# A change to a kernel

A Trainium2 kernel in Tile. Each change is traced through the code before it is run; then its result is given, and at the end why.

## The inputs

From the reference program:

~~~python
D_MODEL = 1024
BATCH = 1
SEQ = 512
DEPTH = 4
N_MIXERS = 3
GRID_W = 64
EPS = 1e-6
CONV_WIDTH = 31
NAT_HEADS = 16
NAT_HEAD_DIM = D_MODEL // NAT_HEADS
NAT_MAX_KH = 8
NAT_KW = 16
RET_HEADS = 4
RET_KEY_DIM = D_MODEL // RET_HEADS
RET_VAL_DIM = 2 * RET_KEY_DIM
RET_CHUNK = 128
RET_ROPE_BASE = 10000.0
FFN_DIM = ((8 * D_MODEL // 3 + 127) // 128) * 128
FFN_CONV_WIDTH = 3
N_CONV_LAYERS = (DEPTH + 2) // 3
N_NAT_LAYERS = (DEPTH + 1) // 3
N_RET_LAYERS = DEPTH // 3
kernel_name = 'hybrid_conv_nat_retention_encoder'
_drawn_inputs = setup_inputs
def setup_inputs(seed: int = 0) -> dict:
    key = jax.random.key(seed)
    ks = iter(jax.random.split(key, 32))
    f32 = jnp.float32
    D = D_MODEL
    def nrm(shape, scale):
        return jax.random.normal(next(ks), shape, f32) * scale
    def gain(shape):
        return 1.0 + nrm(shape, 0.02)
    ret_in = 2 * RET_HEADS * RET_KEY_DIM + 2 * RET_HEADS * RET_VAL_DIM
    hv = RET_HEADS * RET_VAL_DIM
    decay_base = 5.0 + jnp.arange(RET_HEADS, dtype=f32)
    return {
        'x': nrm((BATCH, SEQ, D), 1.0),
        'norm1_g': gain((DEPTH, D)),
        'norm2_g': gain((DEPTH, D)),
        'conv_w_in': nrm((N_CONV_LAYERS, D, 2 * D), D ** -0.5),
        'conv_b_in': nrm((N_CONV_LAYERS, 2 * D), 0.02),
        'conv_dw_w': nrm((N_CONV_LAYERS, CONV_WIDTH, D), CONV_WIDTH ** -0.5),
        'conv_dw_b': nrm((N_CONV_LAYERS, D), 0.02),
        'conv_ln_g': gain((N_CONV_LAYERS, D)),
        'conv_ln_b': nrm((N_CONV_LAYERS, D), 0.02),
        'conv_w_out': nrm((N_CONV_LAYERS, D, D), D ** -0.5),
        'nat_w_qkv': nrm((N_NAT_LAYERS, D, 3 * D), D ** -0.5),
        'nat_q_norm_g': gain((N_NAT_LAYERS, NAT_HEAD_DIM)),
        'nat_k_norm_g': gain((N_NAT_LAYERS, NAT_HEAD_DIM)),
        'nat_rpb': nrm((N_NAT_LAYERS, NAT_HEADS, 2 * NAT_MAX_KH - 1, 2 * NAT_KW - 1), 0.02),
        'nat_w_out': nrm((N_NAT_LAYERS, D, D), D ** -0.5),
        'ret_w_in': nrm((N_RET_LAYERS, D, ret_in), D ** -0.5),
        'ret_log2_inv_decay': decay_base[None, None, :] + nrm((N_RET_LAYERS, 2, RET_HEADS), 0.1),
        'ret_gn_g': gain((N_RET_LAYERS, hv)),
        'ret_w_out': nrm((N_RET_LAYERS, hv, D), hv ** -0.5),
        'ffn_w_up': nrm((DEPTH, D, 2 * FFN_DIM), D ** -0.5),
        'ffn_dw_w': nrm((DEPTH, FFN_CONV_WIDTH, 2 * FFN_DIM), FFN_CONV_WIDTH ** -0.5),
        'ffn_dw_b': nrm((DEPTH, 2 * FFN_DIM), 0.02),
        'ffn_w_down': nrm((DEPTH, FFN_DIM, D), FFN_DIM ** -0.5),
    }
def setup_inputs(seed=0):
    import zlib
    import numpy as np
    out = dict(_drawn_inputs(seed))
    spreads = {}
    factors = {'nat_q_norm_g': 8.0, 'nat_k_norm_g': 8.0, 'nat_rpb': 8.0, 'ret_gn_g': 6.624}
    for name, (base, spread) in spreads.items():
        noise = np.random.default_rng([zlib.crc32(name.encode()), seed]).standard_normal(out[name].shape)
        drawn = base * np.exp(spread * noise) if base else spread * noise
        out[name] = __import__('jax').numpy.asarray(drawn.astype(out[name].dtype))
    for name, factor in factors.items():
        out[name] = (out[name] * factor).astype(out[name].dtype)
    return out
~~~

## The kernel

This version passes the check below. Parts that the changes do not touch are left out, as marked.

~~~python
from contextlib import ExitStack, contextmanager
import concourse.bass as bass
import concourse.tile as tile
from concourse import mybir
from concourse.masks import make_identity
from concourse._compat import with_exitstack
F32 = mybir.dt.float32
F32R = mybir.dt.float32r
I32 = mybir.dt.int32
AF = mybir.ActivationFunctionType
ALU = mybir.AluOpType
AX = mybir.AxisListType
MUL, ADD, SUB = ALU.mult, ALU.add, ALU.subtract
PSUM = bass.MemoryType.PSUM
P = 128
T = 512
D = 1024
KD = D // P
DEPTH = 4
EPS = 1e-6
CW = 31
FT = 22
FC = 3
NH = 16
HD = 64
RH = 4
DTAB = 896
COLS = {}
_n = 0
for _name, _w in (
    ("n1g", 32), ("n2g", 32), ("cbin", 32), ("clg", 16), ("clb", 16), ("qg", 1), ("kg", 1), ("gng", 16), ("logd", 8),
    ("fdw", 4 * 44 * FC), ("fdb", 4 * 44), ("cwd", 2 * CW), ("cbd", 2),
):
    COLS[_name] = _n
    _n += _w
NPAR = _n
STAGES = None
PRE = True
HV = {0: (0, 256), 2: (256, 512), 4: (512, 1024)}
PF = (0,)
S2 = (2, 4, 2, 2)
GS = 2
NQK = 1
RW = "tile"
QL = 136
SH = 4
NA = 9
NPS = (3, 5)
NTMP = 3
NE = 3
NO = 5
NBM = 2
NORM = "D"
NORDER = "p0 a0 p1 a1 p2 w0 a2 p3 a3 w1 w2 w3".split()
NRAW = 2
HPO = 100000
NQZ = 2
BNG = ((0, 16, 16), (16, 28, 24), (28, 30, 30), (30, 31, 31), (31, 32, 32))
NWARM = 13
CD = 6
CORDER = (CD, 0, 1, 2, 3, 4, 5, 7)
CTAPS = (0, 3, 5, 5, 5, 5, 5, 3, 0, 0)
@with_exitstack
def tile_trunk(
    ctx: ExitStack,
    tc: tile.TileContext,
    xT, par, cos, sin, nmask, rel,
    cw_in, cdw, cdb, cw_out, nat_qkv, rpb, nat_out,
    ret_qk, ret_v, ret_g, ret_out, f_up, f_down,
    out,
):
    nc = tc.nc
    const = ctx.enter_context(tc.tile_pool(name="const", bufs=1))
    wraw = ctx.enter_context(tc.tile_pool(name="wraw", bufs=NRAW))
    whi = ctx.enter_context(tc.tile_pool(name="whi", bufs=3))
    wlo = ctx.enter_context(tc.tile_pool(name="wlo", bufs=3))
    small = ctx.enter_context(tc.tile_pool(name="small", bufs=6))
    uid = [0]
    def nm(s):
        uid[0] += 1
        return f"{s}{uid[0]}"
    cur = {}
    def stage_pools(st, tmps, na, nb):
        cur["t"] = st.enter_context(tc.tile_pool(name=nm("tmp"), bufs=tmps, reuse_waits=RW))
        cur["a"] = st.enter_context(tc.tile_pool(name=nm("psa"), bufs=na, space=PSUM, reuse_waits=RW))
        cur["b"] = cur["a"] if nb == 0 else st.enter_context(
            tc.tile_pool(name=nm("psb"), bufs=nb, space=PSUM, reuse_waits=RW))
    psa, psb = "a", "b"
    def bank(which):
        return cur[which].tile([P, T], F32, tag="ps", name=nm("ps"))
    def t512(dt=F32):
        return cur["t"].tile([P, T], dt, tag="t", name=nm("t"))
    def sm(w, dt=F32):
        if w <= 4:
            return small.tile([P, 4], dt, tag="s4", name=nm("sm"), bufs=24)[:, :w]
        if w <= 8:
            return small.tile([P, 8], dt, tag="s8", name=nm("sm"), bufs=8)[:, :w]
        return small.tile([P, 16], dt, tag="s16", name=nm("sm"), bufs=16)[:, :w]
    ident = const.tile([P, P], F32, tag="ident", name="ident")
    make_identity(nc, ident)
    zero = const.tile([P, 1], F32, tag="zero", name="zero")
    nc.vector.memset(zero, 0.0)
    epst = const.tile([P, 1], F32, tag="eps", name="epst")
    nc.vector.memset(epst, EPS)
    x = [const.tile([P, T], F32, tag=f"x{k}", name=f"x{k}") for k in range(KD)]
    xhi = [const.tile([P, T], F32R, tag=f"xh{k}", name=f"xh{k}") for k in range(KD)]
    xlo = [const.tile([P, T], F32R, tag=f"xl{k}", name=f"xl{k}") for k in range(KD)]
    pt = const.tile([P, NPAR], F32, tag="par", name="par")
    png = const.tile([P, 64], F32, tag="png", name="png")
    nc.scalar.dma_start(png, par[:, :64])
    def pc(name, i=0, w=1):
        c = COLS[name] + i
        if c < 64:
            return png[:, c:c + w]
        return pt[:, c:c + w]
    rstd_bc = const.tile([P, T], F32, tag="rbc", name="rstd_bc")
    sqacc = const.tile([P, T], F32, tag="sqacc", name="sqacc")
    rstd_col = const.tile([P, 4], F32, tag="rcol", name="rstd_col")
    def hp():
        return tc.high_priority(None if HPO < 0 else HPO) if HPO else ExitStack()
    def load_raw(src, n):
        raw = wraw.tile([P, D], F32, tag="wr", name=nm("wr"))
        nc.sync.dma_start(raw[:, :n], src)
        return raw
    def load_w(src, n, eng=nc.vector):
        return split_w(load_raw(src, n), n, eng)
    def split_w(raw, n, eng):
        hi = whi.tile([P, D], F32R, tag="wh", name=nm("wh"))
        lo = wlo.tile([P, D], F32R, tag="wl", name=nm("wl"))
        nc.scalar.copy(hi[:, :n], raw[:, :n])
        eng.tensor_tensor(lo[:, :n], raw[:, :n], hi[:, :n].bitcast(F32), SUB)
        return hi, lo
    def mm3(o, wh, wl, ah, al, first, last):
        nc.tensor.matmul(o, wh, ah, start=first, stop=False)
        nc.tensor.matmul(o, wh, al, start=False, stop=False)
        nc.tensor.matmul(o, wl, ah, start=False, stop=last)
    def mm3s(o, wh, wl, ah, al, first, last):
        nc.tensor.matmul(o, ah, wh, start=first, stop=False)
        nc.tensor.matmul(o, ah, wl, start=False, stop=False)
        nc.tensor.matmul(o, al, wh, start=False, stop=last)
    def split(src, hi, lo, n=None):
        state["cast"] = nc.scalar.copy(hi, src)
        return nc.vector.tensor_tensor(lo, src, hi.bitcast(F32), SUB)
# ... lines 144 to 156 left out
    def rsqrt_act(var, w):
        v, q, y, a, r = sm(w), sm(w), sm(w), sm(w), sm(w)
        nc.vector.tensor_scalar(v, var, EPS, None, ADD)
        nc.scalar.activation(q, var, AF.Sqrt, bias=epst)
        state["sqrt"] = nc.scalar.activation(sm(1), q[:, :1], AF.Silu)
        nc.vector.reciprocal(y, q)
        nc.vector.scalar_tensor_tensor(a, y, -0.5, y, MUL, MUL)
        nc.vector.tensor_tensor(a, a, v, MUL)
        nc.vector.scalar_tensor_tensor(r, a, 1.5, y, ADD, MUL)
        return r
    def colsum(acc, ps):
        for b in range(4):
            nc.tensor.transpose(ps[:, b * P:(b + 1) * P], acc[:, b * P:(b + 1) * P], ident)
        c = sm(4)
        nc.vector.tensor_reduce(c, ps.rearrange("p (b f) -> p b f", b=4), AX.X, ADD)
        return c
    def bcast(col, ps):
        for b in range(4):
            nc.tensor.transpose(
                ps[:, b * P:(b + 1) * P], col[:, b:b + 1].broadcast_to([P, P]), ident)
    state = {"late": [], "squares": []}
    @contextmanager
    def behind(*names):
        with ExitStack() as st:
            for n in names:
                st.enter_context(tc.issue_after(state[n].ins))
            yield
    def prep(k, gname, gi, perm=False, square=True, late=0):
# ... lines 185 to 192 left out
        def low():
            nc.vector.scalar_tensor_tensor(ol, src, g, oh.bitcast(F32), MUL, SUB)
# ... lines 195 to 198 left out
        if late == 2:
            state["squares"].append(lambda: squares(k, src, perm, wait=True))
        elif square:
            squares(k, src, perm)
    def squares(k, src, perm=False, eng=nc.gpsimd, wait=False):
        sq = t512() if k else sqacc
        nc.scalar.activation(sq.rearrange("p (c r) -> p r c", r=8) if perm else sq, src, AF.Square)
        if k == 0 and wait:
            state["wait"] = nc.gpsimd.tensor_copy(sm(1), xlo[KD - 1][:, :1].bitcast(F32))
        if k:
            with tc.issue_after(state["wait"].ins) if wait else ExitStack():
                eng.tensor_tensor(sqacc, sq, sqacc, ADD)
    def stats1(ps=None):
        ps = bank(psb) if ps is None else ps
        c = colsum(sqacc, ps)
        v = sm(4)
        nc.vector.tensor_scalar(v, c, 1.0 / D, EPS, MUL, ADD)
        r = rsqrt(v, 4)
        nc.vector.tensor_copy(rstd_col, r)
    def stats2():
        ps = bank(psb)
        bcast(rstd_col, ps)
        nc.scalar.copy(rstd_bc, ps)
    def residual(k, ps, perm=False):
        if perm:
            state["res"] = nc.vector.tensor_tensor(
                x[k].rearrange("p (r c) -> p r c", r=8),
                ps.rearrange("p (c r) -> p r c", r=8),
                x[k].rearrange("p (r c) -> p r c", r=8), ADD)
        else:
            nc.vector.tensor_tensor(x[k], ps, x[k], ADD)
    def ffn(l, after):
        with ExitStack() as st:
            stage_pools(st, 9, 8, 0)
            hp = st.enter_context(tc.tile_pool(name=nm("ffn"), bufs=1, reuse_waits=RW))
            hh, hl = [], []
            def up(n):
                c = n // 2 + FT * (n % 2)
                ps = bank(psa)
                wh, wl = load_w(f_up[l, c], D, nc.gpsimd if n in PF else nc.vector)
                for k in range(KD):
                    s = slice(k * P, (k + 1) * P)
                    mm3(ps, wh[:, s], wl[:, s], xhi[k], xlo[k], k == 0, k == KD - 1)
                if n == 3 and l == 1:
                    stats1(state["spare"])
                if n == S2[l]:
                    stats2()
                return ps
            def mid(j, pv, pg):
# ... lines 248 to 262 left out
                hi = hp.tile([P, T], F32R, tag=f"hh{j}", name=nm("hh"))
                lo = hp.tile([P, T], F32R, tag=f"hl{j}", name=nm("hl"))
# ... lines 265 to 267 left out
            def up_first():
# ... lines 269 to 291 left out
                else:
                    state["spare"] = spare
                return pss
            ups, done = up_first(), 0
            for n in range(1, 2 * FT):
                if n > 1:
                    ups.append(up(n))
                while n >= S2[l] and done < len(ups) // 2:
                    mid(done, ups[2 * done], ups[2 * done + 1])
                    done += 1
            for o in range(KD):
                ps = bank(psa if o % 2 == 0 else psb)
                ws = {}
                for k0, kn in ((0, 8), (8, 7), (15, 7)):
                    w = load_w(f_down[l, o, :, k0 * P:(k0 + kn) * P], kn * P)
                    for i in range(kn):
                        ws[k0 + i] = [t[:, i * P:(i + 1) * P] for t in w]
                if l == DEPTH - 1 and o == KD - 1:
                    for c in (slice(0, 256), slice(256, 512)):
                        for k in range(FT):
                            mm3(ps[:, c], *ws[k], hh[k][:, c], hl[k][:, c], k == 0, k == FT - 1)
                        nc.vector.tensor_tensor(x[o][:, c], ps[:, c], x[o][:, c], ADD)
                        store(o, c)
                else:
                    for k in range(FT):
                        mm3(ps, *ws[k], hh[k], hl[k], k == 0, k == FT - 1)
                    residual(o, ps)
                    after(o)
    def conv(j, after):
        with ExitStack() as st:
            stage_pools(st, 9, 4, 4)
            cp = st.enter_context(tc.tile_pool(name=nm("cv"), bufs=1, reuse_waits=RW))
            y = cp.tile([P, SH, D], F32, tag="y", name=nm("y"))
            bias = cp.tile([P, D], F32, tag="bias", name=nm("bias"))
            early = kind == "conv" and j == 0 and bool(first)
            if not early:
                nc.scalar.dma_start(bias, cdb[j])
            bst = cp.tile([P, SH, len(BNG), 6], F32, tag="bst", name=nm("bst"))
            with ExitStack() as s2:
                up = s2.enter_context(tc.tile_pool(name=nm("cvu"), bufs=1, reuse_waits=RW))
                dp = s2.enter_context(tc.tile_pool(name=nm("cvd"), bufs=2, reuse_waits=RW))
                us = [up.tile([P, SH, QL], F32, tag=f"u{i}", name=nm("u")) for i in range(2)]
                ud = up.tile([P, T + CW - 1], F32, tag="ud", name=nm("ud"))
                yd = up.tile([P, T], F32, tag="yd", name=nm("yd"))
                nc.vector.memset(ud[:, :CW // 2], 0.0)
                nc.vector.memset(ud[:, T + CW // 2:], 0.0)
                for u in us:
                    nc.vector.memset(u[:, :, :4], 0.0)
                    nc.vector.memset(u[:, :, QL - 4:], 0.0)
                def after_squares(ap):
                    nc.vector.tensor_copy(ap, sqacc[:, :1])
                def front(m):
                    where = psb if early and m == CD else psa
                    pa, pg = bank(where), bank(where)
                    ws = state.pop("first", None) if m == CD else None
                    if ws:
                        for k in range(KD):
                            s = slice(k * P, (k + 1) * P)
                            for ps, (wh, wl) in zip((pa, pg), ws):
                                mm3(ps, wh[:, s], wl[:, s], xhi[k], xlo[k], k == 0, k == KD - 1)
                        after_squares(bias[:, :1])
                        nc.scalar.dma_start(bias, cdb[j])
                        stats1()
                        stats2()
                    else:
                        for (ps, c) in ((pg, m + 8), (pa, m)):
                            wh, wl = load_w(cw_in[j, c], D)
                            for k in range(KD):
                                s = slice(k * P, (k + 1) * P)
                                mm3(ps, wh[:, s], wl[:, s], xhi[k], xlo[k], k == 0, k == KD - 1)
                            if m == CD:
                                stats2() if c == m else stats1()
                    ta, tg = t512(), t512()
                    nc.vector.tensor_tensor(tg, pg, rstd_bc, MUL)
                    nc.scalar.activation(tg, tg, AF.Sigmoid, bias=pc("cbin", j * 16 + 8 + m))
                    nc.vector.tensor_tensor(ta, pa, rstd_bc, MUL)
                    if m == CD:
                        nc.vector.scalar_tensor_tensor(
                            ud[:, CW // 2:CW // 2 + T], ta, pc("cbin", j * 16 + m), tg, ADD, MUL)
                        return None
                    u = us[m % 2]
                    state["u"] = nc.vector.scalar_tensor_tensor(
                        u[:, :, 4:4 + P], ta.rearrange("p (q s) -> p s q", s=SH),
                        pc("cbin", j * 16 + m), tg.rearrange("p (q s) -> p s q", s=SH), ADD, MUL)
                    xf = dp.tile([P, 4, QL], F32, tag="xf", name=nm("xf"))
                    for b in range(4):
                        nc.gpsimd.dma_start(xf[:, b, :], u[32 * b:32 * b + 32])
                    X = dp.tile([P, 4, 2, QL], F32R, tag="X", name=nm("X"), bufs=3)
                    split(xf, X[:, :, 0, :], X[:, :, 1, :])
                    return X
                def direct(k0, k1):
                    for k in range(k0, k1):
                        w = pc("cwd", j * CW + k)
                        if k == 0:
                            nc.vector.tensor_scalar(yd, ud[:, :T], w, pc("cbd", j), MUL, ADD)
                        else:
                            nc.vector.scalar_tensor_tensor(yd, ud[:, k:k + T], w, yd, MUL, ADD)
                    if k0 < k1 == CW:
                        ps = bank(psb)
                        yr = yd.rearrange("p (q r) -> p r q", r=SH)
                        for r in range(SH):
                            nc.tensor.transpose(ps[:, r * P:(r + 1) * P], yr[:, r], ident)
                        nc.scalar.copy(y[:, :, CD * P:(CD + 1) * P],
                                       ps.rearrange("p (r c) -> p r c", r=SH))
                def taps(m, X, half):
                    last = m == 7 and half == 1
                    pss = [bank(psb) for _ in range(2 if last else 1)]
                    for i in range(2):
                        ps = pss[-1] if i else pss[0]
                        b = half * 2 + i
                        raw = dp.tile([P, NA, P], F32, tag="wraw", name=nm("wraw"), bufs=5)
                        if early and m * 4 + b < 5:
                            after_squares(raw[:, 0, :1])
                        nc.sync.dma_start(raw.rearrange("p a n -> p (a n)"), cdw[j, m * 4 + b])
                        W = dp.tile([P, NA, 2, P], F32R, tag="W", name=nm("W"), bufs=3)
                        with tc.issue_after(state["u"].ins) if early and m * 4 + b < 5 else ExitStack():
                            split(raw, W[:, :, 0, :], W[:, :, 1, :])
                        o = ps[:, i * 256:(i + 1) * 256]
                        for a in range(NA):
                            nc.tensor.matmul(o, X[:, b, 0, a:a + P],
                                             W[:, a].rearrange("p h n -> p (h n)"),
                                             start=a == 0, stop=False)
                            mm = nc.tensor.matmul(o[:, :P], X[:, b, 1, a:a + P], W[:, a, 0, :],
                                                  start=False, stop=a == NA - 1)
                    c0 = m * P + half * 64
                    pvs = [q.rearrange("p (b h r c) -> p h r b c", b=2, h=2, r=SH) for q in pss]
                    t = t512()[:, :256].rearrange("p (r b c) -> p r b c", r=SH, b=2)
                    bb = bias[:, c0:c0 + 64].rearrange("p (b c) -> p b c", b=2)
                    yv = y[:, :, c0:c0 + 64].rearrange("p r (b c) -> p r b c", b=2)
                    for b in (slice(0, 1), slice(1, 2)) if last else (slice(0, 2),):
                        nb = b.stop - b.start
                        pv = pvs[-1] if b.start else pvs[0]
                        nc.vector.tensor_tensor(
                            t[:, :, b], pv[:, 1, :, b],
                            bb[:, b].unsqueeze(1).broadcast_to([P, SH, nb, 32]), ADD)
                        nc.vector.tensor_tensor(yv[:, :, b], pv[:, 0, :, b], t[:, :, b], ADD)
                        c1 = m * 4 + half * 2 + b.stop
                        for n, (a0, a1, at) in enumerate(BNG):
                            if c1 == at:
                                for r in range(SH):
                                    nc.vector.bn_stats(bst[:, r, n, :], y[:, r, a0 * 32:a1 * 32])
                    if last:
                        wp = bank(psa)
                        with tc.issue_after(mm.ins):
                            for _ in range(NWARM):
                                nc.tensor.matmul(wp, xhi[0][:, :P], xhi[0], start=True, stop=True)
                        with tc.issue_after(state["cast"].ins):
                            nc.scalar.activation(sm(1), zero, AF.Sqrt)
                fr, done = {}, 0
                for n in range(10):
                    if n < 8:
                        fr[n] = front(CORDER[n])
                    direct(done, done + CTAPS[n])
                    done += CTAPS[n]
                    if n >= 3:
                        taps(CORDER[n - 2], fr[n - 2], 1)
                    if 2 <= n <= 8:
                        taps(CORDER[n - 1], fr[n - 1], 0)
            mv = sm(8)
            for r in range(SH):
                nc.vector.bn_aggr(mv[:, 2 * r:2 * r + 2], bst[:, r])
            rs = rsqrt_act(mv.rearrange("p (b t) -> p b t", t=2)[:, :, 1], 4)
            sp = st.enter_context(tc.tile_pool(name=nm("cvs"), bufs=1, reuse_waits=RW))
            sh = [sp.tile([P, T], F32R, tag=f"sh{k}", name=nm("sh")) for k in range(8)]
            sl = [sp.tile([P, T], F32R, tag=f"sl{k}", name=nm("sl")) for k in range(8)]
            def norm(k):
                c = slice(k * P, (k + 1) * P)
                halves = (slice(0, 256), slice(256, 512)) if k == 0 else (slice(0, T),)
                tps = [bank(psb) for _ in halves]
                t = sp.tile([P, T], F32, tag="yn", name=nm("yn"), bufs=4)
                with behind(f"norm{k - 2}") if k > 1 else ExitStack():
                    for r in range(SH):
                        q = slice(r * P, (r + 1) * P)
                        nc.vector.tensor_scalar(t[:, q], y[:, r, c], mv[:, 2 * r:2 * r + 1],
                                                rs[:, r:r + 1], SUB, MUL)
                        nc.tensor.transpose(tps[r * len(halves) // SH][:, q], t[:, q], ident)
                for h, tp in zip(halves, tps):
                    with behind("cast") if k or h.start else ExitStack():
                        nc.scalar.activation(t[:, h], tp[:, h], AF.Silu, bias=pc("clb", j * 8 + k),
                                             scale=pc("clg", j * 8 + k))
                    state["norm"] = state[f"norm{k}"] = split(t[:, h], sh[k][:, h], sl[k][:, h])
                state[f"cast{k}"] = state["cast"]
            def out_mm(ps, w, k, c=slice(0, T)):
                s = slice(k * P, (k + 1) * P)
                mm3(ps[:, c], w[0][:, s], w[1][:, s], sh[k][:, c], sl[k][:, c],
                    k == 0 and c.start == 0, k == 7)
            def finish(o, ps):
                xv = x[o].rearrange("p (q r) -> p r q", r=SH)
                nc.vector.tensor_tensor(xv, ps.rearrange("p (r q) -> p r q", r=SH), xv, ADD)
                after(o)
# ... lines 482 to 492 left out
            for o in range(2, 8):
                ps = bank(psa)
                if o in (3, 4):
                    w = tuple(sp.tile([P, D], F32R, tag=f"w{o}{i}", name=nm("wx")) for i in range(2))
# ... lines 497 to 503 left out
    def nat(after):
        PER = 4
        with ExitStack() as st:
            stage_pools(st, NTMP, *NPS)
            np1 = st.enter_context(tc.tile_pool(name=nm("nat"), bufs=1, reuse_waits=RW))
            np2 = st.enter_context(tc.tile_pool(name=nm("nat2"), bufs=2, reuse_waits=RW))
            mask = np1.tile([P, 3, 256], F32, tag="mask", name=nm("mask"))
            nc.scalar.dma_start(mask, nmask.rearrange("p (v k) -> p v k", v=3))
            kstart = (0, 64, 192, 256)
            qzs = [[np1.tile([P, 2, T], F32R, tag=f"qz{n}{i}", name=nm("qz")) for i in range(2)]
                   for n in range(NQZ)]
            zz = np1.tile([P, 1], F32, tag="zz", name=nm("zz"))
# ... lines 516 to 534 left out
            def proj(g):
                qk = np2.tile([P, 2, 4, 256], F32, tag="qk", name=nm("qk"), bufs=NQK)
                for part in range(2):
                    pss = part_proj(g, part)
                    with hp():
                        ss = np2.tile([P, 16], F32, tag="ss", name=nm("ss"))
# ... lines 541 to 563 left out
                va = np2.tile([P, 4, 2, 256], F32R, tag="va", name=nm("va"))
                vs = np2.tile([P, 3, 2, 256], F32R, tag="vs", name=nm("vs"))
# ... lines 566 to 576 left out
            def att_prep(g, pi, qk):
                qz = qzs[(2 * g + pi) % NQZ]
                kh = np2.tile([P, T], F32R, tag="kh", name=nm("kh"))
                kl = np2.tile([P, T], F32R, tag="kl", name=nm("kl"))
# ... lines 581 to 596 left out
            def att_pair(g, pi, qz, kh, kl, va, vs):
                hi = np1.tile([P, T], F32R, tag="oh", name=nm("oh"), bufs=NO)
                lo = np1.tile([P, T], F32R, tag="ol", name=nm("ol"), bufs=NO)
                bms = []
                for i2 in range(2):
                    W = np2.tile([P, 384], F32, tag="W", name=nm("W"))
                    nc.sync.dma_start(W, wd[g * PER + pi * 2 + i2])
                    bm = np1.tile([P, 3, 256], F32, tag="bm", name=nm("bm"), bufs=NBM)
# ... lines 605 to 615 left out
            def att_step(pi, i2, pr, qz, kh, kl, bm, va, vs):
                hh = pi * 2 + i2
                S = bank(psb)
# ... lines 619 to 624 left out
                e = np1.tile([P, T], F32, tag="e", name=nm("e"), bufs=NE)
# ... lines 626 to 643 left out
                ph = np2.tile([P, T], F32R, tag="ph", name=nm("ph"))
                pl = np2.tile([P, T], F32R, tag="pl", name=nm("pl"))
# ... lines 646 to 656 left out
            def att(g, qk, va, vs):
                if PRE:
                    pre = [att_prep(g, pi, qk) for pi in range(2)]
                    return [att_pair(g, pi, *pre[pi], va, vs) for pi in range(2)]
                return [att_pair(g, pi, *att_prep(g, pi, qk), va, vs) for pi in range(2)]
            def wout(g, ohl):
                for o4 in range(2):
                    wh, wl = load_w(nat_out[g, o4], D)
                    for oi in range(4):
                        o = o4 * 4 + oi
                        ps = bank(psa)
                        for k in range(2):
                            s = slice((oi * 2 + k) * P, (oi * 2 + k + 1) * P)
                            mm3(ps, wh[:, s], wl[:, s], ohl[k][0], ohl[k][1], k == 0, k == 1)
                        residual(o, ps, perm=True)
                        if g == 3:
                            after(o)
# ... lines 674 to 682 left out
    def log_gamma(rp):
        def sm(w, dt=F32):
            return rp.tile([P, 8], dt, tag="lgt", name=nm("lgt"), bufs=8)
# ... lines 686 to 729 left out
    def ret(after):
        with ExitStack() as st:
            stage_pools(st, 9, 4, 4)
            rp = st.enter_context(tc.tile_pool(name=nm("ret"), bufs=1, reuse_waits=RW))
            for n in ("z", "s", "s2", "ser", "w", "m", "ln"):
                lg[n] = rp.tile([P, 8], F32, tag="lg" + n, name=nm("lg"))
            lgam = log_gamma(rp)
            cs = rp.tile([P, T], F32, tag="cs", name=nm("cs"))
            sn = rp.tile([P, T], F32, tag="sn", name=nm("sn"))
            nc.scalar.dma_start(cs, cos)
            nc.scalar.dma_start(sn, sin)
            rl = rp.tile([P, DTAB], F32, tag="rel", name=nm("rel"))
            nc.scalar.dma_start(rl, rel)
            def table(h):
                tb = rp.tile([P, DTAB], F32, tag="dt", name=nm("dt"))
                t2 = rp.tile([P, DTAB], F32, tag="dt2", name=nm("dt2"))
                nc.vector.tensor_scalar(tb, rl, 0.0, lgam[:, h:h + 1], ALU.max, MUL)
                nc.vector.tensor_scalar(t2, rl, 0.0, lgam[:, 4 + h:5 + h], ALU.min, MUL)
                nc.vector.tensor_tensor(tb, tb, t2, SUB)
                nc.scalar.activation(tb, tb, AF.Exp)
                return tb
            def qkproj(h):
                res = []
                for part in range(2):
# ... lines 754 to 773 left out
                    for i in range(2):
                        hi = rp.tile([P, T], F32R, tag=f"qk{part}{i}h", name=nm("qkh"))
                        lo = rp.tile([P, T], F32R, tag=f"qk{part}{i}l", name=nm("qkl"))
# ... lines 777 to 779 left out
            def vproj(h):
# ... lines 781 to 791 left out
                for tb in range(4):
                    hi = rp.tile([P, T], F32R, tag=f"v{tb}h", name=nm("vh"))
                    lo = rp.tile([P, T], F32R, tag=f"v{tb}l", name=nm("vl"))
# ... lines 795 to 799 left out
            def scores(h, qk, tb):
                aa = []
                for a in range(4):
# ... lines 803 to 811 left out
                    hi = rp.tile([P, T], F32R, tag=f"a{a}h", name=nm("ah"))
                    lo = rp.tile([P, T], F32R, tag=f"a{a}l", name=nm("al"))
# ... lines 814 to 816 left out
            def gproj(h, i0, i1):
                gs = []
                for i in range(i0, i1):
# ... lines 820 to 826 left out
                    gt = rp.tile([P, T], F32, tag=f"g{i}", name=nm("g"))
# ... lines 828 to 830 left out
            def av(h, aa, vv):
                oo = []
                for ib in range(4):
# ... lines 834 to 838 left out
                    bs = small.tile([P, 6], F32, tag="bs", name=nm("bs"))
                    nc.vector.bn_stats(bs, ps)
                    mv = small.tile([P, 2], F32, tag="mv", name=nm("mv"))
# ... lines 842 to 845 left out
                    o = rp.tile([P, T], F32, tag=f"o{ib}", name=nm("o"))
# ... lines 847 to 849 left out
            def gate(h, oo, gs, e0, e1):
                yy = []
                for e in range(e0, e1):
# ... lines 853 to 859 left out
                    hi = rp.tile([P, T], F32R, tag=tag + "h", name=nm("yh"))
                    lo = rp.tile([P, T], F32R, tag=tag + "l", name=nm("yl"))
# ... lines 862 to 864 left out
            def wout(h, yy):
                for o2 in range(4):
                    wh, wl = load_w(ret_out[h, o2], D)
                    for oi in range(2):
                        ps = bank(psa)
                        for e in range(4):
                            s = slice((oi * 4 + e) * P, (oi * 4 + e + 1) * P)
                            mm3(ps, wh[:, s], wl[:, s], yy[e][0], yy[e][1], e == 0, e == 3)
                        residual(o2 * 2 + oi, ps)
            def part(ps, w, yy, oi, first, last):
                for e in range(4):
                    s = slice((oi * 4 + e) * P, (oi * 4 + e + 1) * P)
                    mm3(ps, w[0][:, s], w[1][:, s], yy[e][0], yy[e][1],
                        first and e == 0, last and e == 3)
            def pair_wout(pss, h, o2, yy):
                w = load_w(ret_out[h, o2], D)
                for oi in range(2):
                    part(pss[oi], w, yy, oi, h == 2, h == 3)
                    if h == 3:
                        residual(o2 * 2 + oi, pss[oi])
                        after(o2 * 2 + oi)
# ... lines 886 to 912 left out
    def nat_bias():
        dram = ctx.enter_context(
            tc.tile_pool(name="dram", bufs=1, space=bass.MemoryType.DRAM))
        gp = dram.tile([NH, 8, 504], F32, tag="gp", name="gp")
        wd = dram.tile([NH, P, 384], F32, tag="wd", name="wd")
        with tc.tile_pool(name="zp", bufs=1) as zp:
            z = zp.tile([P, 504], F32, tag="z", name="z")
            nc.gpsimd.memset(z, 0.0)
            nc.gpsimd.dma_start(gp.rearrange("h r k -> (h r) k"), z)
        for r in range(8):
            nc.gpsimd.dma_start(
                gp[:, r, 128:128 + 248].rearrange("h (d r) -> h d r", r=8), rpb[:, :, 7 - r:15 - r])
        for c in range(16):
            nc.gpsimd.dma_start(wd[:, c * 8:c * 8 + 8, :], gp[:, :, (15 - c) * 8:(15 - c) * 8 + 384])
        return wd
    seq = STAGES
    if seq is None:
        seq = []
        for l in range(DEPTH):
            seq.append((("conv", "nat", "ret")[l % 3], l))
            seq.append(("ffn", l))
    def prep_for(i):
        kind, l = seq[i]
        return lambda k: prep(k, "n2g" if kind == "ffn" else "n1g", l * 8, kind == "nat", late=(1 + (l == 1)) * (kind == "ffn"))
    def store(k, c=slice(0, T)):
        nc.sync.dma_start(out[k * P:(k + 1) * P, c], x[k][:, c])
    def load_x(k):
        nc.sync.dma_start(x[k], xT[k * P:(k + 1) * P, :])
    kind, l = seq[0]
    first = []
    if kind == "conv":
        for c in (CD, CD + 8):
            first.append((wraw.tile([P, D], F32, tag="wr", name=nm("wr")),
                          whi.tile([P, D], F32R, tag="wh", name=nm("wh")),
                          wlo.tile([P, D], F32R, tag="wl", name=nm("wl")),
                          cw_in[l // 3, c]))
    halves = HV
    for k in range(KD):
        if k in halves:
            a, b = halves[k]
            load_x(k)
            for i, (raw, hi, lo, src) in enumerate(first):
                (nc.scalar if i and k < 4 else nc.sync).dma_start(raw[:, a:b], src[:, a:b])
        else:
            load_x(k)
    nc.sync.dma_start(pt[:, 64:], par[:, 64:])
    with ExitStack() as st:
        stage_pools(st, 9, 8, 0)
        wz, wp = t512(F32R), bank(psa)
        nc.vector.memset(wz.bitcast(F32), 0.0)
        for _ in range(10):
            nc.tensor.matmul(wp, wz[:, :P], wz, start=True, stop=True)
        for k in range(KD):
            for i in range(2):
                if k in halves and first:
                    a, b = halves[k]
                    raw, hi, lo, src = first[i]
                    split(raw[:, a:b], hi[:, a:b], lo[:, a:b])
                if i == 0:
                    prep(k, "n2g" if kind == "ffn" else "n1g", l * 8, kind == "nat", square=False)
        with tc.issue_after(state["hi"].ins):
            for k in range(KD):
                squares(k, x[k], kind == "nat", nc.vector)
# ... lines 976 to 978 left out
    for i, (kind, l) in enumerate(seq):
        if wd is None and (i > 0 or kind == "nat"):
            wd = nat_bias()
        after = prep_for(i + 1) if i + 1 < len(seq) else store
        if kind == "ffn":
            ffn(l, after)
        elif kind == "conv":
            conv(l // 3, after)
        elif kind == "nat":
            nat(after)
        else:
            ret(after)
def _layout(inp):
    import numpy as np
    f = {k: np.asarray(v) for k, v in inp.items()}
    def tiles(w):
        *lead, a, b = w.shape
        w = w.reshape(*lead, a // P, P, b // P, P)
        n = len(lead)
        w = w.transpose(*range(n), n + 2, n + 1, n, n + 3)
        return w.reshape(*lead, b // P, P, a)
    def cols(v):
        *lead, a = v.shape
        return np.moveaxis(v.reshape(-1, P), 1, 0)
    par = np.zeros((P, NPAR), np.float32)
    def put(name, v):
        par[:, COLS[name]:COLS[name] + v.shape[1]] = v
    put("n1g", cols(f["norm1_g"]))
    put("n2g", cols(f["norm2_g"]))
    put("cbin", cols(f["conv_b_in"]))
    put("clg", cols(f["conv_ln_g"]))
    put("clb", cols(f["conv_ln_b"]))
    put("qg", np.concatenate([f["nat_q_norm_g"][0]] * 2)[:, None])
    put("kg", np.concatenate([f["nat_k_norm_g"][0]] * 2)[:, None])
    put("gng", cols(f["ret_gn_g"]))
    put("logd", np.repeat(f["ret_log2_inv_decay"].reshape(1, 8), P, 0))
    put("fdw", f["ffn_dw_w"].reshape(4, FC, 44, P).transpose(3, 0, 2, 1).reshape(P, -1))
    put("fdb", cols(f["ffn_dw_b"]))
    cd = slice(CD * P, (CD + 1) * P)
    put("cwd", f["conv_dw_w"][:, :, cd].transpose(2, 0, 1).reshape(P, -1))
    put("cbd", f["conv_dw_b"][:, cd].T)
    half = 128
    theta = (np.float32(1.0) / (np.float32(10000.0) ** np.linspace(0.0, 1.0, half, dtype=np.float32))).astype(np.float32)
    ang = (np.arange(T, dtype=np.float32)[None, :] * theta[:, None]).astype(np.float32)
    cos = np.cos(ang.astype(np.float64)).astype(np.float32)
    sin = np.sin(ang.astype(np.float64)).astype(np.float32)
    cl = np.arange(16)[:, None, None, None]
    kc = np.arange(32)[None, None, :, None]
    masks = []
    for b, ks in ((0, 0), (1, 8), (3, 32)):
        c = 16 * b + cl
        start = np.clip(c - 8, 0, 48)
        ok = (ks + kc >= start) & (ks + kc < start + 16)
        m = np.where(ok, np.float32(0.0), np.float32(-1e30))
        masks.append(np.broadcast_to(m, (16, 8, 32, 8)).reshape(P, 256))
    nmask = np.stack(masks, 1).reshape(P, 768).astype(np.float32)
    rel = (np.arange(DTAB)[None, :] - 384 - np.arange(P)[:, None]).astype(np.float32)
    cdw = np.zeros((2, 32, 32, SH, NA, SH, 32), np.float32)
    taps = f["conv_dw_w"].reshape(2, CW, 32, 32)
    ci = np.arange(32)
    for sh in range(SH):
        for r in range(SH):
            for a in range(NA):
                tap = SH * a + sh - r - 1
                if 0 <= tap < CW:
                    cdw[:, :, ci, sh, a, r, ci] = taps[:, tap]
    qkv = f["nat_w_qkv"][0].reshape(2, 4, P, 3, 4, 256).transpose(3, 4, 0, 2, 1, 5)
    nout = f["nat_w_out"][0].reshape(4, 2, P, 2, 4, P).transpose(0, 3, 2, 4, 1, 5)
    rw = f["ret_w_in"][0]
    rv = rw[:, 2048:4096].reshape(4, 2, P, 4, 512).transpose(3, 0, 2, 1, 4)
    rout = f["ret_w_out"][0].reshape(4, 4, P, 4, 2, P).transpose(0, 3, 2, 4, 1, 5)
    arrays = {
        "xT": f["x"][0].T,
# ... lines 1052 to 1071 left out
def kernel(**inputs):
# ... lines 1073 to 1077 left out
    args = [
        nc.dram_tensor(f"in_{n}", a.shape, mybir.dt.from_np(a.dtype), kind="ExternalInput").ap()
        for n, a in arrays.items()
    ]
    args.append(nc.dram_tensor("out_0", (D, T), F32, kind="ExternalOutput").ap())
# ... lines 1083 to 1087 left out
~~~

## The check

Each version is built for the chip and then run in the instruction-level simulator with its race detector on. The run must end, and the outputs must be finite and agree with the reference within bounds. A version can fail by a data race, a semaphore race, a deadlock, NaN or inf, wrong values, a read of memory that it has not written, or a refusal by the build. The simulator fills memory that was never written with NaN and refuses most reads of bytes that still belong to an earlier tile. Tile gives a tile its slot at its first write; tiles of one tag take their slots in the order in which the code first writes them, while other ready work may be reordered; a deadlock over slots is found when the kernel is built.

## Change 1, to the kernel above

~~~diff
--- before.py
+++ after.py
@@ -29,7 +29,7 @@
 _n = 0
 for _name, _w in (
     ("n1g", 32), ("n2g", 32), ("cbin", 32), ("clg", 16), ("clb", 16), ("qg", 1), ("kg", 1), ("gng", 16), ("logd", 8),
-    ("fdw", 4 * 44 * FC), ("fdb", 4 * 44), ("cwd", 2 * CW), ("cbd", 2),
+    ("fdw", 4 * 44 * FC), ("fdb", 4 * 44), ("cwd", 2 * CW * 2), ("cbd", 2 * 2),
 ):
     COLS[_name] = _n
     _n += _w
@@ -57,9 +57,11 @@
 NQZ = 2
 BNG = ((0, 16, 16), (16, 28, 24), (28, 30, 30), (30, 31, 31), (31, 32, 32))
 NWARM = 13
-CD = 6
-CORDER = (CD, 0, 1, 2, 3, 4, 5, 7)
-CTAPS = (0, 3, 5, 5, 5, 5, 5, 3, 0, 0)
+CDIR = (0, 6)
+CORDER = (0, 6, 1, 2, 3, 4, 5, 7)
+CB = P
+CSTEP = ((0, 0, 0, 31), (1, 1, 0, 2), (2, 1, 2, 7), (3, 1, 7, 12), (4, 1, 12, 17), (5, 1, 17, 22), (6, 1, 22, 27), (7, 1, 27, 31))
+CDONE = {6: (0,), 7: (1,)}
 @with_exitstack
 def tile_trunk(
     ctx: ExitStack,
@@ -319,38 +321,40 @@
                     after(o)
     def conv(j, after):
         with ExitStack() as st:
-            stage_pools(st, 9, 4, 4)
+            stage_pools(st, 7, 4, 4)
             cp = st.enter_context(tc.tile_pool(name=nm("cv"), bufs=1, reuse_waits=RW))
             y = cp.tile([P, SH, D], F32, tag="y", name=nm("y"))
-            bias = cp.tile([P, D], F32, tag="bias", name=nm("bias"))
+            bias = cp.tile([P, D - CB], F32, tag="bias", name=nm("bias"))
             early = kind == "conv" and j == 0 and bool(first)
             if not early:
-                nc.scalar.dma_start(bias, cdb[j])
+                nc.scalar.dma_start(bias, cdb[j][:, CB:])
             bst = cp.tile([P, SH, len(BNG), 6], F32, tag="bst", name=nm("bst"))
             with ExitStack() as s2:
                 up = s2.enter_context(tc.tile_pool(name=nm("cvu"), bufs=1, reuse_waits=RW))
                 dp = s2.enter_context(tc.tile_pool(name=nm("cvd"), bufs=2, reuse_waits=RW))
                 us = [up.tile([P, SH, QL], F32, tag=f"u{i}", name=nm("u")) for i in range(2)]
-                ud = up.tile([P, T + CW - 1], F32, tag="ud", name=nm("ud"))
-                yd = up.tile([P, T], F32, tag="yd", name=nm("yd"))
-                nc.vector.memset(ud[:, :CW // 2], 0.0)
-                nc.vector.memset(ud[:, T + CW // 2:], 0.0)
+                uds = [up.tile([P, T + CW - 1], F32, tag=f"ud{i}", name=nm("ud")) for i in range(2)]
+                yds = [up.tile([P, T], F32, tag=f"yd{i}", name=nm("yd")) for i in range(2)]
+                acc = bank(psb)
+                for ud in uds:
+                    nc.vector.memset(ud[:, :CW // 2], 0.0)
+                    nc.vector.memset(ud[:, T + CW // 2:], 0.0)
                 for u in us:
                     nc.vector.memset(u[:, :, :4], 0.0)
                     nc.vector.memset(u[:, :, QL - 4:], 0.0)
                 def after_squares(ap):
                     nc.vector.tensor_copy(ap, sqacc[:, :1])
                 def front(m):
-                    where = psb if early and m == CD else psa
+                    where = psb if early and m == CORDER[0] else psa
                     pa, pg = bank(where), bank(where)
-                    ws = state.pop("first", None) if m == CD else None
+                    ws = state.pop("first", None) if m == CORDER[0] else None
                     if ws:
                         for k in range(KD):
                             s = slice(k * P, (k + 1) * P)
                             for ps, (wh, wl) in zip((pa, pg), ws):
                                 mm3(ps, wh[:, s], wl[:, s], xhi[k], xlo[k], k == 0, k == KD - 1)
                         after_squares(bias[:, :1])
-                        nc.scalar.dma_start(bias, cdb[j])
+                        nc.scalar.dma_start(bias, cdb[j][:, CB:])
                         stats1()
                         stats2()
                     else:
@@ -359,15 +363,15 @@
                             for k in range(KD):
                                 s = slice(k * P, (k + 1) * P)
                                 mm3(ps, wh[:, s], wl[:, s], xhi[k], xlo[k], k == 0, k == KD - 1)
-                            if m == CD:
+                            if m == CORDER[0]:
                                 stats2() if c == m else stats1()
                     ta, tg = t512(), t512()
                     nc.vector.tensor_tensor(tg, pg, rstd_bc, MUL)
                     nc.scalar.activation(tg, tg, AF.Sigmoid, bias=pc("cbin", j * 16 + 8 + m))
                     nc.vector.tensor_tensor(ta, pa, rstd_bc, MUL)
-                    if m == CD:
+                    if m in CDIR:
                         nc.vector.scalar_tensor_tensor(
-                            ud[:, CW // 2:CW // 2 + T], ta, pc("cbin", j * 16 + m), tg, ADD, MUL)
+                            uds[CDIR.index(m)][:, CW // 2:CW // 2 + T], ta, pc("cbin", j * 16 + m), tg, ADD, MUL)
                         return None
                     u = us[m % 2]
                     state["u"] = nc.vector.scalar_tensor_tensor(
@@ -379,33 +383,40 @@
                     X = dp.tile([P, 4, 2, QL], F32R, tag="X", name=nm("X"), bufs=3)
                     split(xf, X[:, :, 0, :], X[:, :, 1, :])
                     return X
-                def direct(k0, k1):
+                def direct(i, k0, k1):
+                    ud, yd = uds[i], yds[i]
                     for k in range(k0, k1):
-                        w = pc("cwd", j * CW + k)
-                        if k == 0:
-                            nc.vector.tensor_scalar(yd, ud[:, :T], w, pc("cbd", j), MUL, ADD)
+                        w, win = pc("cwd", (j * 2 + i) * CW + k), ud[:, k:k + T]
+                        if i == 0 and k:
+                            pr = up.tile([P, T], F32, tag="pr", name=nm("pr"), bufs=2)
+                            nc.scalar.activation(pr, win, AF.Copy, scale=w)
+                            nc.gpsimd.tensor_tensor(yd, pr, yd, ADD)
+                        elif k == 0:
+                            nc.vector.tensor_scalar(acc if i else yd, win, w, pc("cbd", j * 2 + i),
+                                                    MUL, ADD)
                         else:
-                            nc.vector.scalar_tensor_tensor(yd, ud[:, k:k + T], w, yd, MUL, ADD)
-                    if k0 < k1 == CW:
-                        ps = bank(psb)
-                        yr = yd.rearrange("p (q r) -> p r q", r=SH)
+                            nc.vector.scalar_tensor_tensor(yd if k == CW - 1 else acc, win, w, acc,
+                                                           MUL, ADD)
+                def gather(i):
+                    ps = bank(psb)
+                    yr = yds[i].rearrange("p (q r) -> p r q", r=SH)
+                    with tc.issue_after(state["tap"].ins):
                         for r in range(SH):
                             nc.tensor.transpose(ps[:, r * P:(r + 1) * P], yr[:, r], ident)
-                        nc.scalar.copy(y[:, :, CD * P:(CD + 1) * P],
-                                       ps.rearrange("p (r c) -> p r c", r=SH))
+                    nc.scalar.copy(y[:, :, CDIR[i] * P:(CDIR[i] + 1) * P],
+                                   ps.rearrange("p (r c) -> p r c", r=SH))
                 def taps(m, X, half):
                     last = m == 7 and half == 1
                     pss = [bank(psb) for _ in range(2 if last else 1)]
                     for i in range(2):
                         ps = pss[-1] if i else pss[0]
                         b = half * 2 + i
-                        raw = dp.tile([P, NA, P], F32, tag="wraw", name=nm("wraw"), bufs=5)
-                        if early and m * 4 + b < 5:
+                        raw = dp.tile([P, NA, P], F32, tag="wraw", name=nm("wraw"), bufs=4)
+                        if early and CORDER.index(m) * 4 + b < 4 * len(CDIR) + 4:
                             after_squares(raw[:, 0, :1])
                         nc.sync.dma_start(raw.rearrange("p a n -> p (a n)"), cdw[j, m * 4 + b])
                         W = dp.tile([P, NA, 2, P], F32R, tag="W", name=nm("W"), bufs=3)
-                        with tc.issue_after(state["u"].ins) if early and m * 4 + b < 5 else ExitStack():
-                            split(raw, W[:, :, 0, :], W[:, :, 1, :])
+                        split(raw, W[:, :, 0, :], W[:, :, 1, :])
                         o = ps[:, i * 256:(i + 1) * 256]
                         for a in range(NA):
                             nc.tensor.matmul(o, X[:, b, 0, a:a + P],
@@ -416,7 +427,7 @@
                     c0 = m * P + half * 64
                     pvs = [q.rearrange("p (b h r c) -> p h r b c", b=2, h=2, r=SH) for q in pss]
                     t = t512()[:, :256].rearrange("p (r b c) -> p r b c", r=SH, b=2)
-                    bb = bias[:, c0:c0 + 64].rearrange("p (b c) -> p b c", b=2)
+                    bb = bias[:, c0 - CB:c0 - CB + 64].rearrange("p (b c) -> p b c", b=2)
                     yv = y[:, :, c0:c0 + 64].rearrange("p r (b c) -> p r b c", b=2)
                     for b in (slice(0, 1), slice(1, 2)) if last else (slice(0, 2),):
                         nb = b.stop - b.start
@@ -430,6 +441,7 @@
                             if c1 == at:
                                 for r in range(SH):
                                     nc.vector.bn_stats(bst[:, r, n, :], y[:, r, a0 * 32:a1 * 32])
+                    state["tap"] = mm
                     if last:
                         wp = bank(psa)
                         with tc.issue_after(mm.ins):
@@ -437,15 +449,18 @@
                                 nc.tensor.matmul(wp, xhi[0][:, :P], xhi[0], start=True, stop=True)
                         with tc.issue_after(state["cast"].ins):
                             nc.scalar.activation(sm(1), zero, AF.Sqrt)
-                fr, done = {}, 0
+                fr, nd = {}, len(CDIR)
                 for n in range(10):
                     if n < 8:
                         fr[n] = front(CORDER[n])
-                    direct(done, done + CTAPS[n])
-                    done += CTAPS[n]
-                    if n >= 3:
+                    for (at, i, k0, k1) in CSTEP:
+                        if at == n:
+                            direct(i, k0, k1)
+                    if n - 2 >= nd:
                         taps(CORDER[n - 2], fr[n - 2], 1)
-                    if 2 <= n <= 8:
+                    for i in CDONE.get(n, ()):
+                        gather(i)
+                    if nd <= n - 1 < 8:
                         taps(CORDER[n - 1], fr[n - 1], 0)
             mv = sm(8)
             for r in range(SH):
@@ -941,7 +956,7 @@
     kind, l = seq[0]
     first = []
     if kind == "conv":
-        for c in (CD, CD + 8):
+        for c in (CORDER[0], CORDER[0] + 8):
             first.append((wraw.tile([P, D], F32, tag="wr", name=nm("wr")),
                           whi.tile([P, D], F32R, tag="wh", name=nm("wh")),
                           wlo.tile([P, D], F32R, tag="wl", name=nm("wl")),
@@ -1014,9 +1029,9 @@
     put("logd", np.repeat(f["ret_log2_inv_decay"].reshape(1, 8), P, 0))
     put("fdw", f["ffn_dw_w"].reshape(4, FC, 44, P).transpose(3, 0, 2, 1).reshape(P, -1))
     put("fdb", cols(f["ffn_dw_b"]))
-    cd = slice(CD * P, (CD + 1) * P)
-    put("cwd", f["conv_dw_w"][:, :, cd].transpose(2, 0, 1).reshape(P, -1))
-    put("cbd", f["conv_dw_b"][:, cd].T)
+    cd = list(CDIR)
+    put("cwd", f["conv_dw_w"].reshape(2, CW, 8, P)[:, :, cd].transpose(3, 0, 2, 1).reshape(P, -1))
+    put("cbd", f["conv_dw_b"].reshape(2, 8, P)[:, cd].transpose(2, 0, 1).reshape(P, -1))
     half = 128
     theta = (np.float32(1.0) / (np.float32(10000.0) ** np.linspace(0.0, 1.0, half, dtype=np.float32))).astype(np.float32)
     ang = (np.arange(T, dtype=np.float32)[None, :] * theta[:, None]).astype(np.float32)
~~~

### Trace

1. The hunks in order.
 - `COLS`: `cwd` grows from 62 to 124 columns and `cbd` from 2 to 4.
 - Constants: `CD` and `CTAPS` give way to `CDIR = (0, 6)`, `CORDER = (0, 6, 1, 2, 3, 4, 5, 7)`, `CB = 128`, `CSTEP` and `CDONE`.
 - `conv` pools: tmp goes from 9 to 7 buffers, and `bias` becomes [128, 896].
 - Two `uds`, two `yds`, and a PSUM tile `acc` from `psb` (4 banks).
 - `front`: the first-block tests use `CORDER[0]`, and the direct write goes to `uds[CDIR.index(m)]`.
 - `direct(i, k0, k1)`: block 0 runs on ScalarE plus GpSimd through tag `pr`; block 6 runs on VectorE through `acc`.
 - `gather(i)`: transposes and the copy into `y`, now a separate function.
 - `taps`: `wraw` has 4 buffers instead of 5, the `early` window changes, the `issue_after` on the split goes, `bias` is indexed by `c0 - CB`, and `state["tap"]` is set.
 - Main loop: rewritten around `CSTEP`, `nd` and `CDONE`.
 - `first` loads use `CORDER[0]`, and `_layout` packs two direct blocks.

2. Are the parameter columns consistent? `w = pc("cwd", (j * 2 + i) * CW + k)` reads order (j, i, k). The host array (2, 31, 8, 128) is indexed to (2, 31, 2, 128), and `.transpose(3, 0, 2, 1)` gives (128, j, i, k). The width is 2·2·31 = 124. `cbd` goes through `transpose(2, 0, 1)` to (128, j, i), width 4. `cwd` starts beyond column 64, so `pc` reads `pt`, which is loaded by `nc.sync.dma_start(pt[:, 64:], par[:, 64:])`. Consistent.

3. Is `bias` in range? Tapped blocks are 1 to 5 and 7. For m=1, half 0, `c0 - CB` = 0. For m=7, half 1, c0 = 960 and the slice is 832:896, the end of the tile. The DMA source is `cdb[j][:, CB:]`, 896 columns. In range.

4. Does space grow? Per partition, in bytes: the second `ud` adds 2168, the second `yd` 2048, `pr` 4096 and the parameters 256. Removed are 4096 (two tmp slots), 4608 (one `wraw`) and 512 (`bias`). The net is a saving of 648 bytes.

5. Are the `direct` operands legal? For i=1, `tensor_scalar` writes fp32 into `acc` from SBUF. Then `scalar_tensor_tensor` reads `win` in SBUF and `acc` in PSUM, which is a single PSUM tensor input. At k=30 it writes `yds[1]`. On the PSUM page the Trainium skill allows VectorE 4-byte writes and one PSUM tensor input. For i=0 the GpSimd add touches only `pr` and `yd`, both SBUF. The ScalarE Copy takes a pointer scale; ACTIVATE accepts a per-partition scale, and no printed line refuses it.

6. Are all 31 taps covered? i=0 runs 0 to 31 at n=0. i=1 runs 0–2 at n=1, 2–7, 7–12, 12–17, 17–22, 22–27, and 27–31 at n=7. `uds[0]` is filled by `front(0)` at n=0 and `uds[1]` by `front(6)` at n=1, each before its taps. Complete.

7. Can `acc` starve `psb`? In the early case `front(0)` takes two `psb` banks and `stats1`/`stats2` two more. `acc` is first written at n=1, after pa and pg have been read by `tg` and `ta` on VectorE, which precede it in the code. From then until n=7 it holds one bank, leaving three for `taps` and `gather`. Each of those is drained by VectorE or ScalarE without needing the next tile. The two-bank last `taps` comes at n=9, after `acc` is finished. No cycle appears.

8. Does the `wraw` early window fit? Block m=1 has index 2, so 2·4+b runs 8 to 11, all below 12. That covers four tiles and the four buffers. The removed `issue_after` on `split` was an ordering hint; the data dependency on `raw` remains.

9. Loop by hand, with `nd = 2`.
 - n=0: `front(0)`, then all of block 0's taps.
 - n=1: `front(6)`.
 - n=2: `front(1)`, no taps.
 - n=3: `front(2)`, then `taps(1, half 0)`, as 2 ≤ 2.
 - n=4: `taps(1, half 1)`, then `taps(2, half 0)`.
 - n=5: `taps(2, half 1)`, `taps(3, half 0)`.
 - n=6: `taps(CORDER[4] = 3, half 1)`, then `gather(0)` from `CDONE`, then `taps(4, half 0)`.
 - n=7: `taps(4, half 1)`, `gather(1)`, `taps(5, half 0)`.
 - n=8: `taps(5, half 1)`, `taps(7, half 0)`.
 - n=9: `taps(7, half 1)`.
 `state["tap"]` exists by n=3, so both gathers find it.

10. Who writes `y` before `bn_stats` reads it? `BNG` was left unchanged. Its second entry, (16, 28, 24), fires at m=5, half 1 (20+2+2 = 24), n=8. It reads channels 512 to 896, blocks 4, 5 and 6. `gather(1)` wrote block 6 at n=7, so that entry is sound. Entries at 30, 31 and 32 lie in block 7.

11. The first entry is (0, 16, 16). `c1 = m * 4 + half * 2 + b.stop` for m=3, half 1 is 12+2+2 = 16, so it fires inside `taps(3, X, 1)` at n=6. It executes `nc.vector.bn_stats(bst[:, r, n, :], y[:, r, a0 * 32:a1 * 32])` over `y[:, r, 0:512]`, including columns 0:128 of block 0. The only writer of those columns is `gather(0)`, with `nc.scalar.copy(y[:, :, CDIR[i] * P:(CDIR[i] + 1) * P], ...)`. In the loop body, `for i in CDONE.get(n, ()): gather(i)` stands after the half-1 `taps` call of the same n.

12. Could scheduling put the copy first? Tile derives dependencies from trace order. The `bn_stats` is traced first, so the later copy is a write after that read and waits for it. `gather(0)`'s transposes also follow `state["tap"]`, the last matmul of that same `taps` call. Nothing else, no memset included, fills `y[:, :, 0:128]`. `y` is a fresh tile in a new pool, and its first writes are to block 1's columns. In the earlier code block 0 was a tap block written by n=2, so this read had a writer.

13. Consequence in the first convolution: four `bn_stats` reads per partition take 128 columns that this tile never received. Those bytes are either NaN fill or still belong to an earlier stage's tile. Had the read been allowed, NaN would spread through `bst`, `bn_aggr` and `rs`. The read itself comes first.

14. Weighing: parameter packing, bias offsets, space, PSUM occupancy and operand legality all held. The one fault is the order at n=6, where block 0's statistics precede its gather. It is certain on every schedule because the dependency runs the wrong way. The forecast is a refused read of unwritten `y` bytes in the first convolution, with NaN as its consequence if it were let through.

Verdict before the run: it reads memory that it has not written, or goes out of bounds (chance of passing: 3 in 100).

### Result

The version read memory that it had not written, or went out of bounds.

~~~text
RuntimeError: Attempt to read data for sbuf tensor y22_213 (id: 52) accessed memory that's potentially conflicting with
  - t13_184 (line 94, id: 47)
~~~

## Trying a fix

Step 11 found this fault. The message's `y22_213` (id 52) is `conv`'s `y`; the unwritten columns of block 0 that the refused read touches still count as bytes of `t13_184` (line 94, id 47), a `t512` tile. The repair tried here traces `gather(0)` before `taps(3, X, 1)`; `CDONE` alone decides that.

~~~diff
--- before.py
+++ after.py
@@ -62,5 +62,5 @@
 CB = P
 CSTEP = ((0, 0, 0, 31), (1, 1, 0, 2), (2, 1, 2, 7), (3, 1, 7, 12), (4, 1, 12, 17), (5, 1, 17, 22), (6, 1, 22, 27), (7, 1, 27, 31))
-CDONE = {6: (0,), 7: (1,)}
+CDONE = {5: (0,), 7: (1,)}
 @with_exitstack
 def tile_trunk(
~~~

At n=5 `gather(0)` follows `taps(2, X, 1)`, so `state["tap"]` exists, and block 0's 31 taps are traced since n=0. The n=6 `bn_stats` then depends on its copy; block 6 is still gathered at n=7, before its statistics at n=8. The gather takes one of the three `psb` banks beside `acc`, as before, and no space is added. The remaining risk is a slot cycle from the earlier gather, or a later fault hidden by the refused read. Chance of passing: 90 in 100.

The patched version passed the check.

The run confirms that gathering block 0 at n=5 cures the refused read and that no later fault was hidden; the patched version was not run on a chip. Nothing of the change is undone; block 0's gather is only traced at n=5 instead of n=6. "`CDONE` alone decides that" is false: in the loop body `gather(i)` stands after the half-1 `taps`, and moving it ahead is another place to mend.

## Why change 1 failed

The rule is the checker's, and it holds for most reads: a read may not touch bytes that its tile has not written and that still belong to an earlier tile. Tile keeps a read and a later write in the order in which they are traced, so a copy traced after the read cannot supply it.

In the passing kernel block 0 was a tap block, written at n=2 and n=3, ahead of its statistics at n=6. On a chip (not run) the program order alone would feed leftover bytes into the mean and variance, so the normalised values would be wrong.

The trace in hindsight. Step 11 decided it, and step 12 correctly found no other writer.

Step 12 is false in "block 0 was a tap block written by n=2". With `CORDER = (CD, 0, 1, 2, 3, 4, 5, 7)` block 0 has index 1, so half 0 falls at n=2 and half 1 at n=3. The conclusion stands, because the old read also came at n=6.

Step 1 is false in that all of block 0 runs on ScalarE plus GpSimd: its tap k=0 is a `tensor_scalar` on VectorE. The fault does not turn on it.

The result settles step 13's alternative for the bytes that the message names: they still belonged to an earlier tile, a `t` tile. The NaN that steps 13 and 14 expect from an allowed read therefore does not follow from the bytes that the message names, since such bytes may hold that tile's finite values. The patched version passes with the space, PSUM and operand lines of steps 4, 5 and 7 unchanged.

To carry over. When a block moves from an early producer to a deferred gather, run the loop for each read that spans that block and check that the gather is traced before that read.
